# A change to a kernel

A Trainium2 kernel in Tile for eight cores. Each change is traced through the code before it is run; then its result is given, and at the end why.

## The inputs

From the reference program:

~~~python
D_MODEL = 1024
BATCH = 1
SEQ = 1024
DEPTH = 2
N_META = 16
EXPAND = 2
D_INNER = EXPAND * D_MODEL
BLOCK = 128
ROPE_THETA = 10000.0
EPS = 1e-6
NEG_INF = -1e30
MLA_HEADS = 8
MLA_Q_RANK = 384
MLA_KV_RANK = 256
MLA_NOPE = 128
MLA_ROPE = 64
MLA_QK = MLA_NOPE + MLA_ROPE
MLA_V = 128
MLA_WIDTH = MLA_HEADS * MLA_V
SWA_HEADS = 8
SWA_KV_HEADS = 2
SWA_REP = SWA_HEADS // SWA_KV_HEADS
SWA_HEAD_DIM = 128
SWA_WINDOW = 128
SWA_WIDTH = SWA_HEADS * SWA_HEAD_DIM
SWA_KV_WIDTH = SWA_KV_HEADS * SWA_HEAD_DIM
LRU_WIDTH = D_INNER
LRU_BLOCKS = 16
LRU_BLOCK_DIM = LRU_WIDTH // LRU_BLOCKS
LRU_C = 8.0
CONV_WIDTH = 4
CONV_PAD_LEFT = 2
CONV_PAD_RIGHT = 1
EVEN_SPLITS = (MLA_Q_RANK, MLA_KV_RANK, MLA_ROPE, SWA_WIDTH, SWA_KV_WIDTH, SWA_KV_WIDTH, D_INNER)
EVEN_IN = MLA_Q_RANK + MLA_KV_RANK + MLA_ROPE + SWA_WIDTH + 2 * SWA_KV_WIDTH + D_INNER
ODD_SPLITS = (LRU_WIDTH, D_INNER)
ODD_IN = LRU_WIDTH + D_INNER
N_EVEN = (DEPTH + 1) // 2
N_ODD = DEPTH // 2
~~~

The reference program's inputs, by name, type and shape, before any split over the cores:

~~~text
x: bfloat16 [1, 1024, 1024]
meta_tokens: bfloat16 [16, 1024]
norm_g: bfloat16 [2, 1024]
even_w_in: bfloat16 [1, 1024, 4288]
mla_g_q_lat: bfloat16 [1, 384]
mla_g_kv_lat: bfloat16 [1, 256]
mla_w_uq: bfloat16 [1, 384, 8, 192]
mla_w_ukv: bfloat16 [1, 256, 8, 256]
mla_g_qn: bfloat16 [1, 192]
mla_g_kn: bfloat16 [1, 192]
swa_g_qn: bfloat16 [1, 128]
swa_g_kn: bfloat16 [1, 128]
swa_sink: bfloat16 [1, 8]
even_w_out: bfloat16 [1, 2048, 1024]
odd_w_in: bfloat16 [1, 1024, 4096]
lru_conv_w: bfloat16 [1, 4, 2048]
lru_conv_b: bfloat16 [1, 2048]
lru_w_a: bfloat16 [1, 2, 16, 128, 128]
lru_b_a: bfloat16 [1, 2, 2048]
lru_w_x: bfloat16 [1, 2, 16, 128, 128]
lru_b_x: bfloat16 [1, 2, 2048]
lru_lambda: bfloat16 [1, 2, 2048]
odd_w_out: bfloat16 [1, 2048, 1024]
~~~

## The kernel

This version passes the check below. Parts that the changes do not touch are left out, as marked.

~~~python
import numpy as np
import concourse.bass as bass
from concourse import mybir
BF = mybir.dt.bfloat16
FP = mybir.dt.float32
HF = mybir.dt.float16
ACT = mybir.ActivationFunctionType
ALU = mybir.AluOpType
AX = mybir.AxisListType
W8 = ("core_a", "core_b", "hbm")
GROUPS = [list(range(8))]
T = 1040
# ... lines 13 to 33 left out
    cm, sm = cs(64)
# ... lines 35 to 43 left out
def _consts():
# ... lines 45 to 49 left out
    ones = np.ones((128, 128), np.float32)
    perm64 = np.zeros((128, 64), np.float32)
    perm64[r[:64], (r[:64] + 32) % 64] = 1
    dup = np.zeros((128, 128), np.float32)
    dup[r[:64], r[:64]] = 1
    dup[r[:64], r[:64] + 64] = 1
    sel = np.zeros((128, 128), np.float32)
    sel[64] = 192.0
    sel[96] = 192.0
    hf = np.concatenate([ident, ones, perm, perm64, dup, sel], 1).astype(np.float16)
    i = r[:, None]
    j = r[None, :]
    prev = np.where(j >= i, 0.0, -1e30)
# ... lines 63 to 69 stand in the diff
    import contextlib
    te, ve, se, gp, sy = nc.tensor, nc.vector, nc.scalar, nc.gpsimd, nc.sync
    big_np, own_np = _tables()
    con_np = _consts()
    tab_d = nc.inline_tensor(big_np, name="ropetab")
    own_d = nc.inline_tensor(own_np, name="ropeown")
    con_d = nc.inline_tensor(con_np, name="consts")
    pid = nc.partition_id()
    def after(dma, ins_):
        tc.add_manual_dep(
            dma.ins, ins_.ins.name,
            mybir.DependencyInfo(mybir.DependencyClass.Sync, mybir.DependencyReason.DATA), reason="pace")
    LNEXP = "natural_log_exp_and_others"
    with contextlib.ExitStack() as es:
        cst = es.enter_context(tc.sbuf_pool(name="cst", bufs=1))
        esp = contextlib.ExitStack()
        ps = esp.enter_context(tc.tile_pool(name="ps", bufs=1, space=bass.MemoryType.PSUM))
        def pbig(name):
            return ps.tile([128, 1024], FP, name=name, tag="big", bufs=2)
        def pmid(shape, dt=FP, name="mid"):
            return ps.tile(shape, dt, name=name, tag="mid", bufs=2)
        def psw(shape, dt=FP, name="sw"):
            return ps.tile(shape, dt, name=name, tag="sw", bufs=1)
        def psm(shape, dt=FP, name="sm"):
            return ps.tile(shape, dt, name=name, tag="sm", bufs=1)
        es0 = contextlib.ExitStack()
        p0 = es0.enter_context(tc.sbuf_pool(name="p0", bufs=1))
# ... lines 97 to 99 left out
        R_, M_ = slice(0, 1024), slice(1024, 1040)
        se.preload_act_table_set(LNEXP)
        xt = cst.tile([128, 1024], BF, name="xt")
        xm = p0.tile([16, 1024], BF, name="xm", tag="th", bufs=2)
        xm2 = cst.tile([2, 1024], BF, name="xm2")
        con = cst.tile([128, con_np.shape[1]], BF, name="con")
        rowsg = cst.tile([16, 128], BF, name="rowsg")
# ... lines 107 to 113 stand in the diff
        ve.memset(epsc[:], EPS)
# ... lines 115 to 131 stand in the diff
        def row1(r, src, n=1, lo=0, hi=128):
            sy.dma_start(out=rows1[r:r + n, lo:hi], in_=src)
        w_sp = p0.tile([128, 8, 1216], BF, name="w_sp", tag="A")
        win = ins["even_w_in"][0].rearrange("(k p) e -> p k e", p=128)
        for h in range(2):
            ks_ = slice(4 * h, 4 * h + 4)
            sy.dma_start(out=w_sp[:, ks_, 0:704], in_=win[:, ks_, 0:704])
        w_q = p0.tile([128, 8, 128], BF, name="w_q")
# ... lines 140 to 152 stand in the diff
            se.activation(out, tmp, ACT.Exp, scale=-0.5)
        zst = p0.tile([128, 1], FP, name="zst")
        zr = p0.tile([128, 1], FP, name="zr")
        zl = p0.tile([128, 1], FP, name="zl")
        mst = p0.tile([16, 1], FP, name="mst")
        mrs = p0.tile([16, 1], FP, name="mrs")
        mls = p0.tile([16, 1], FP, name="mls")
        junk = p0.tile([128, 1024], BF, name="junk", tag="mpt", bufs=2)
        junk2 = p0.tile([16, 1024], BF, name="junk2", tag="th", bufs=2)
        se.activation(junk[:], xt[:], ACT.Square, accum_out=zst[:])
        ve.tensor_tensor(junk2[:], xm[:], xm[:], ALU.mult)
        ve.tensor_reduce(mst[:], junk2[:], AX.X, ALU.add)
        rstd(zr[:], zst[:], 1024.0, zl[:])
        rstd(mrs[:], mst[:], 1024.0, mls[:])
# ... lines 167 to 170 left out
        for h in range(2):
            hs_ = slice(h * 512, h * 512 + 512)
            ve.scalar_tensor_tensor(zt[:, hs_], xt[:, hs_], zr[:, 0:1], g0b[:, hs_], ALU.mult, ALU.mult)
            zp = pmid([128, 4, 128], HF, name="zps")
            zps.append(zp)
            for k in range(4):
                kk = 4 * h + k
                te.transpose(zp[:, k], zt[:, kk * 128:(kk + 1) * 128], identh)
# ... lines 179 to 184 stand in the diff
                inc = cc.remote_dma_broadcast_einops(o, i, remote_sem=cc.sems[0], **kw)
                cc.wait_inc(cc.sems[0], inc, acquire=[o])
                return cc.last_trigger
        coll(zall[:], zsend[:], "s0", repeat="R p k f -> S p R k f")
        zm = p0.tile([16, 1024], HF, name="zm", tag="th", bufs=2)
        ve.scalar_tensor_tensor(zm[:], xm[:], mrs[:], g0b[0:16], ALU.mult, ALU.mult)
        zpm = psw([128, 8, 16], HF, name="zpm")
        for k in range(8):
            te.transpose(zpm[:, k], zm[:, k * 128:(k + 1) * 128], identh[0:16, 0:16])
        ve.tensor_copy(zc[:, :, 128:144], zpm[:])
        def ld(o, i, a=None):
            d_ = sy.dma_start(out=o, in_=i)
            after(d_, zcopy if a is None else a)
        wuq = p0.tile([128, 3, 192], BF, name="wuq")
# ... lines 199 to 212 stand in the diff
        row1(CB, ins["lru_conv_b"][0].rearrange("(j p) -> j p", p=128), 2)
        row1(BA, ins["lru_b_a"][0].rearrange("d (j p) -> (d j) p", p=128), 4)
        row1(BX, ins["lru_b_x"][0].rearrange("d (j p) -> (d j) p", p=128), 4)
        sink = p0.tile([128, 1], BF, name="sink")
        sy.dma_start(out=sink[:], in_=ins["swa_sink"][0:1, 0:1].to_broadcast([128, 1]))
        SCQ, SKV, SKP, NA = 0, 384, 640, 768
# ... lines 219 to 221 left out
        met = p0.tile([128, 8, 16], HF, name="met")
        kp2 = p0.tile([128, 2, 144], HF, name="kp2")
        cols0 = cst.tile([128, 32], FP, name="cols0")
        rps0 = psm([128, 32], BF, name="rps0")
        te.transpose(rps0[:], rows0[:], identb[0:32, 0:32])
        ve.tensor_copy(cols0[:], rps0[:])
        lps = []
        for col, nb in ((0, 3), (384, 2)):
            lp = pmid([128, nb, 144], name="lp")
# ... lines 231 to 237 left out
            lps.append(sq)
        pp = psm([64, 144], name="pp")
        for k in range(8):
            te.matmul(pp[:], w_sp[:, k, 640:704], zc[:, k], start=k == 0, stop=k == 7)
        stb = pbig("stb")
# ... lines 243 to 245 left out
        def lat_stats(i, nb, dim):
            for b in range(nb):
                te.matmul(lst[i], onesb, lps[2 * i + 1][:, b], start=b == 0, stop=b == nb - 1)
            rstd(rs[:, i], lst[i], dim, rl[:, i])
        def lat_out(i, nb, off, mb):
            lp = lps[2 * i]
# ... lines 252 to 259 stand in the diff
        lat_stats(1, 2, 256.0)
        pab = p0.tile([64, 2, 144], HF, name="pab")
        for q in range(2):
            ve.scalar_tensor_tensor(pab[:, q], pp[:], cols0[0:64, GKR:GKR + 1], town[0:64, 2 + q], ALU.mult, ALU.mult)
        pst = psw([128, 2, 144], name="pst")
        te.matmul(pst[:, 0], onesb[0:64, :], psq[:], start=True, stop=True)
        te.matmul(pst[0:64, 1], identh[0:64, 0:64], pab[:, 0], start=True, stop=False)
        te.matmul(pst[0:64, 1], perm64[0:64, :], pab[:, 1], start=False, stop=True)
        lat_out(0, 3, SCQ, 0)
        ve.tensor_copy(kp2[0:64, 0], pst[0:64, 1])
        ve.tensor_scalar(kp2[64:128, 0], pst[64:128, 0], 1.0 / 192, None, ALU.mult)
# ... lines 271 to 279 stand in the diff
            gp.tensor_scalar(wkf[:, k], wukv[:, k], cols0[:, GKL + k:GKL + k + 1], 1.0, ALU.mult, ALU.mult)
        for k in range(3):
# ... lines 282 to 291 stand in the diff
        qm = psm([128, 16], name="qm")
        for c in range(2):
            for k in range(8):
                te.matmul(qb[:, c * 512:(c + 1) * 512], w_q[:, k], zall[:, 4 * c:4 * c + 4, k, :],
                          start=k == 0, stop=k == 7)
        for k in range(8):
            te.matmul(qm[:], w_q[:, k], zc[:, k, 128:144], start=k == 0, stop=k == 7)
# ... lines 299 to 307 stand in the diff
                te.matmul(kp[:, b], w_sp[:, k, 704 + b * 128:704 + b * 128 + 128], zc[:, k],
# ... lines 309 to 315 stand in the diff
            te.matmul(np1[:], zc[:, k, 0:128], w_sp[:, k, 960:1216], start=k == 0, stop=k == 7)
        te.matmul(kst[:], onesb, sqk[:], start=True, stop=True)
        krs = p0.tile([128, 2, 144], FP, name="krs")
        krl = p0.tile([128, 2, 144], FP, name="krl")
        rstd(krs[:], kst[:], 128.0, krl[:])
        se.copy(sndB[:, SVS:SVS + 256], np1[:])
        kn_ = p0.tile([128, 2, 144], HF, name="kn_")
        ve.scalar_tensor_tensor(kn_[:], kp[:], cols0[:, SGK:SGK + 1], krs[:], ALU.mult, ALU.mult)
        kab = p0.tile([128, 2, 2, 144], HF, name="kab")
        for q in range(2):
            ve.tensor_tensor(kab[:, q], kn_[:], town[:, q:q + 1, :].to_broadcast([128, 2, 144]), ALU.mult)
        np2 = pmid([16, 256], name="np2")
        for k in range(8):
            te.matmul(np2[:], zc[:, k, 128:144], w_sp[:, k, 960:1216], start=k == 0, stop=k == 7)
        se.copy(vsm[:], np2[:])
        kro = pmid([128, 2, 144], name="kro")
        te.matmul(kro[:], identh, kab[:, 0], start=True, stop=False)
# ... lines 333 to 346 stand in the diff
            ld(w0[:, 2 * c:2 * c + 2], w0v[:, 2 * c:2 * c + 2], kcopy)
        w1r = cst.tile([128, 8, 4, 128], BF, name="w1r")
        w1v = ins["odd_w_in"][0].rearrange("(k p) e -> p k e", p=128)
        ld(w1r[:, :, 0:2], w1v[:, :, bass.ds(pid * 256, 256)].rearrange("p k (j f) -> p k j f", j=2), kcopy)
        ld(w1r[:, :, 2:4], w1v[:, :, bass.ds(pid * 256 + 2048, 256)].rearrange("p k (j f) -> p k j f", j=2), kcopy)
        wlr = cst.tile([128, 2, 2, 2, 128], BF, name="wlr")
        for q, nm in enumerate(("lru_w_a", "lru_w_x")):
# ... lines 354 to 434 stand in the diff
            n = 128 if t0 < 8 else 16
            vp = psw([128, 4, 128], name="vp")
            for t in range(t0, t0 + nt):
                for k in range(2):
                    lt = latA[:, t, SKV + k * 128:SKV + k * 128 + 128] if t < 8 else met[:, 3 + k]
                    te.matmul(vp[0:n, t - t0], lt, wkf[:, k, 128:256], start=k == 0, stop=k == 1)
            se.copy(vv[0:n, t0:t0 + nt], vp[0:n, 0:nt])
        tmg = p0.tile([128, T], HF, name="tmg")
        ve.tensor_scalar(tmg[:], tab[:, 2], cols[:, GQR:GQR + 1], None, ALU.mult)
        ve.tensor_tensor(q2T[:, R_], q2p[:], tmg[:, R_], ALU.mult)
        se.activation(sq2[0:64, R_], q2p[0:64], ACT.Square)
        se.activation(sq1[:, M_], mm_[:, 0], ACT.Square)
        se.activation(sq2[0:64, M_], mm_[0:64, 1], ACT.Square)
# ... lines 448 to 474 left out
        ve.scalar_tensor_tensor(spl[:], spl[:], 0.0, ab[:], ALU.max, ALU.add)
        ve.tensor_scalar(spl[:], spl[:], -4.0, None, ALU.mult)
        ve.tensor_scalar(bh[:], cols[:, BA:BA + 8], 0.5, None, ALU.mult)
        pv_ = nc.vector.partition_id()
        g4 = nc.vector.snap(pv_ // 4)
        ksT = p0.tile([128, T], HF, name="ksT")
        vsw = p0.tile([128, 8, 128], HF, name="vsw")
        vsmw = p0.tile([16, 128], HF, name="vsmw")
        ve.tensor_copy(ksT[:, R_].rearrange("p (r f) -> p r f", r=8), latB[:, :, bass.ds(g4 * 128 + SKS, 128)])
        ve.tensor_copy(vsw[:], latB[:, :, bass.ds(g4 * 128 + SVS, 128)])
        ve.tensor_copy(ksT[:, M_], met[:, bass.ds(g4 + 6, 1), :].rearrange("p a f -> p (a f)"))
        ve.tensor_copy(vsmw[:], vsm[:, bass.ds(g4 * 128, 128)])
        nsink = p0.tile([128, 1], FP, name="nsink")
# ... lines 488 to 500 stand in the diff
                ve.tensor_tensor(ys[m][:, t0:t0 + nt, 0:128], o.rearrange("p (s f) -> p s f", s=nt),
                                 gl[:, 0:w].rearrange("p (s f) -> p s f", s=nt), ALU.mult)
            else:
                ve.tensor_tensor(ys[m][:, :, 128:130], o.rearrange("p (s f) -> p s f", s=8),
                                 gl[:, 0:16].rearrange("p (s f) -> p s f", s=8), ALU.mult)
# ... lines 506 to 511 left out
        slv = p0.tile([128, 9], FP, name="slv")
        osb = p0.tile([128, T], FP, name="osb", tag="C")
        st = {}
# ... lines 515 to 520 left out
        def swa_s(t):
            n = 128 if t < 8 else 16
            tc0 = t * 128
            qt = qsT[:, tc0:tc0 + n]
            sc = psw([128, 400], name="sc")
            st["sc", t] = sc
            if t == 8:
                te.matmul(sc[0:n, 0:128], qt, ksT[:, 0:128], start=True, stop=False)
                te.matmul(sc[0:n, 0:128], identb[0:16, 0:16], masks[0:16, 256:384], start=False, stop=True)
                te.matmul(sc[0:n, 128:144], qt, ksT[:, M_], start=True, stop=True)
            else:
                if 0 < t < 7:
                    te.matmul(sc[:, 0:256], qt,
                              ksT[:, R_].rearrange("p (b f) -> p b f", f=128)[:, t - 1:t + 2:2, :],
                              start=True, stop=False)
                    te.matmul(sc[:, 0:256], identb, masks[:, 0:256], start=False, stop=True)
                else:
                    kb = 1 if t == 0 else 6
                    mo = 128 if t == 0 else 0
                    te.matmul(sc[:, 128:256], qt, ksT[:, kb * 128:kb * 128 + 128], start=True, stop=False)
                    te.matmul(sc[:, 128:256], identb, masks[:, mo:mo + 128], start=False, stop=True)
                te.matmul(sc[:, 256:384], qt, ksT[:, tc0:tc0 + 128], start=True, stop=True)
                te.matmul(sc[:, 384:400], qt, ksT[:, M_], start=True, stop=True)
        def swa_max(t):
            n = 128 if t < 8 else 16
            _, lo, hi, _ = kbs_of(t)
            ve.tensor_reduce(smr[0:n, t:t + 1], st["sc", t][0:n, lo:hi], AX.X, ALU.max)
            ve.tensor_scalar(snm[0:n, t:t + 1], smr[0:n, t:t + 1], nscq[0:n, t:t + 1], nsink[0:n, :], ALU.mult, ALU.min)
        def swa_exp(t):
            n = 128 if t < 8 else 16
            _, lo, hi, _ = kbs_of(t)
            pt = p0.tile([128, 400], HF, name="spt", tag="spt", bufs=2)
            st["pt", t] = pt
            se.activation(pt[0:n, lo:hi], st["sc", t][0:n, lo:hi], ACT.Exp, bias=snm[0:n, t:t + 1],
                          scale=scq[0:n, t:t + 1], accum_out=sl_[0:n, t:t + 1])
        def swa_tr(t):
            n = 128 if t < 8 else 16
            kbs, _, _, mcol = kbs_of(t)
            nk = len(kbs)
            pt = st["pt", t]
            ptp = psm([128, 8, 128], HF, name="ptp")
            st["ptp", t] = ptp
            for i, (co, kb) in enumerate(kbs):
                te.transpose(ptp[:, i, 0:n], pt[0:n, co:co + 128], identh[0:n, 0:n])
# ... lines 565 to 570 stand in the diff
            n = 128 if t < 8 else 16
            kbs, _, _, _ = kbs_of(t)
            pts = st["pts", t]
            op_ = st["ptp", t][:, 4:6].rearrange("p a f -> p (a f)").bitcast(FP)
            for i, (co, kb) in enumerate(kbs):
# ... lines 576 to 590 stand in the diff
        nmx = p0.tile([128, 9], FP, name="nmx")
        lsum = p0.tile([128, 3, 9], FP, name="lsum")
        pT = p0.tile([128, 9, T], HF, name="pT", tag="A")
        pm_all = p0.tile([128, 9, 16], HF, name="pm_all")
        ve.memset(nmx[:], 0.0)
        ve.memset(lsum[:], 0.5)
        def mla_meta():
            smm = pmid([128, 9, 16], name="smm")
            for t in range(9):
                n = 128 if t < 8 else 16
                te.matmul(smm[0:n, t], q1T[:, t * 128:t * 128 + n], k1T[:, M_], start=True, stop=False)
                te.matmul(smm[0:n, t], q2T[:, t * 128:t * 128 + n], k2T[:, M_], start=False, stop=True)
            ve.memset(sms[:], 0.0)
# ... lines 604 to 607 left out
        def mla_s(t):
            n = 128 if t < 8 else 16
            ts_ = slice(t * 128, t * 128 + n)
            sb_ = pbig("ms")
            st["sb", t] = sb_
            for c in range(2):
                te.matmul(sb_[0:n, CS[c]], q1T[:, ts_], k1T[:, CS[c]], start=True, stop=False)
            for c in range(2):
                te.matmul(sb_[0:n, CS[c]], q2T[:, ts_], k2T[:, CS[c]], start=False, stop=True)
        def mla_max(t):
            n = 128 if t < 8 else 16
            ve.tensor_reduce(mxr[0:n, t:t + 1], st["sb", t][0:n], AX.X, ALU.max)
            ve.scalar_tensor_tensor(nmx[0:n, t:t + 1], mxr[0:n, t:t + 1], mxm[0:n, t:t + 1], nscm[0:n, t:t + 1],
                                    ALU.max, ALU.mult)
        def mla_exp(t):
            n = 128 if t < 8 else 16
            pt = p0.tile([128, 1024], HF, name="mpt", tag="mpt", bufs=2)
            st["mpt", t] = pt
            se.activation(pt[0:n], st["sb", t][0:n], ACT.Exp, bias=nmx[0:n, t:t + 1], scale=scm[0:n, t:t + 1],
                          accum_out=lsum[0:n, 0, t:t + 1])
        def mla_tr(t):
            n = 128 if t < 8 else 16
            ts_ = slice(t * 128, t * 128 + n)
            tp = pmid([128, 8, 128], HF, name="mtp")
# ... lines 632 to 663 stand in the diff
            gb = st["gb", m]
            for k in range(8):
                te.matmul(gb[:, CS[c]], w_g[:, k, m], zall[:, 4 * c:4 * c + 4, k, :], start=k == 0, stop=k == 7)
            th = p0.tile([128, 512], HF, name="thh", tag="thh", bufs=2)
            se.activation(th[:], gb[:, CS[c]], ACT.Tanh, scale=0.5)
            ve.scalar_tensor_tensor(gs[:, m, CS[c]], th[:], 1.0, gb[:, CS[c]], ALU.add, ALU.mult)
        def gate_meta():
            gm = pmid([128, 2, 16], name="gm")
            for m in range(2):
                for k in range(8):
                    te.matmul(gm[:, m], w_g[:, k, m], zc[:, k, 128:144], start=k == 0, stop=k == 7)
            th = p0.tile([128, 2, 16], HF, name="thm")
# ... lines 676 to 726 stand in the diff
        esp.close()
        ps = es.enter_context(tc.tile_pool(name="ps1", bufs=1, space=bass.MemoryType.PSUM))
        def pbig(name):
            return ps.tile([128, 1024], FP, name=name, tag="big", bufs=2)
        def pmid(shape, dt=FP, name="mid"):
            return ps.tile(shape, dt, name=name, tag="mid", bufs=3)
        def psm(shape, dt=FP, name="sm"):
            return ps.tile(shape, dt, name=name, tag="sm", bufs=1)
        colsg = cst.tile([128, 16], FP, name="colsg")
        rpsg = psm([128, 16], BF, name="rpsg")
        te.transpose(rpsg[:], rowsg[:], identb[0:16, 0:16])
# ... lines 738 to 746 left out
        for k0 in (0, 3, 6):
            nk = min(3, 8 - k0)
# ... lines 749 to 758 left out
        for k0, nk, hp in hps:
# ... lines 760 to 787 left out
        def proj1(b, name):
            pb = pbig(name)
# ... lines 790 to 798 left out
        for j in range(2):
# ... lines 800 to 816 left out
            for d in range(2):
                ths = []
                for q in range(2):
# ... lines 820 to 824 left out
                    th = p1.tile([128, T], HF, name="thl", tag="thl%d" % q, bufs=2)
# ... lines 826 to 848 left out
        for j in range(2):
            gb, gm = proj1(2 + j, "g1")
            th = p1.tile([128, 1024], HF, name="thg", tag="thg", bufs=2)
# ... lines 852 to 873 left out
        sy.dma_start(out=outs[0][0].rearrange("(r p) f -> p r f", p=128), in_=fall[:])
        es1.close()
~~~

## The check

Each version is built for the chip and then run in the instruction-level simulator with its race detector on. The run must end, and the outputs must be finite and agree with the reference within bounds. A version can fail by a data race, a semaphore race, a deadlock, NaN or inf, wrong values, a read of memory that it has not written, or a refusal by the build. The simulator fills memory that was never written with NaN and refuses most reads of bytes that still belong to an earlier tile. Tile gives a tile its slot at its first write; tiles of one tag take their slots in the order in which the code first writes them, while other ready work may be reordered; a deadlock over slots is found when the kernel is built. The race detector takes semaphore waits and drains, with what follows from them, as order. Queue order serves between TensorE's matmuls and transposes, except in the row-tile case below; on another engine it does not order a compute instruction's write after an earlier compute instruction's read, whatever the distance. It also counts as data races, when nothing orders them, two engines on one PSUM bank and 32-partition quadrant, reads included; two matmuls from different row tiles of one tiling mode into one bank and quadrant; and two Pool instructions in which different Q7 cores both read or both write the same 16 partitions, the cores being counted from each operand's start partition. A wait on an engine's compute instruction covers its earlier compute instructions. Most reads of SBUF or PSUM bytes last written under another tensor's name are refused, padding included.

## Change 1, to the kernel above

~~~diff
--- before.py
+++ after.py
@@ -63,7 +63,8 @@
     nxt = np.where(j <= i, 0.0, -1e30)
     mm = np.where(j <= 112 + i, 0.0, -1e30)
     bf = np.concatenate([ident, ones, prev, nxt, mm], 1).astype(ml_dtypes.bfloat16)
-    u = np.concatenate([hf[:, 0:256].view(np.uint16), bf.view(np.uint16), hf[:, 256:].view(np.uint16)], 1)
+    u = np.concatenate([hf[:, 0:256].view(np.uint16), hf[:, 384:448].view(np.uint16), bf.view(np.uint16),
+                        hf[:, 256:384].view(np.uint16), hf[:, 448:].view(np.uint16)], 1)
     return u.view(ml_dtypes.bfloat16)
 def kernel(tc, ins, outs):
     nc = tc.nc
@@ -107,7 +108,7 @@
         rows0 = cst.tile([32, 128], BF, name="rows0")
         rows1 = cst.tile([64, 128], BF, name="rows1")
         g0b = p0.tile([128, 1024], BF, name="g0b", tag="qraw")
-        wrm = p0.tile([128, 512], BF, name="wrm", tag="gl", bufs=2)
+        wrm = p0.tile([128, 512], BF, name="wrm", tag="warm")
         ve.memset(wrm[:], 0.0)
         ve.memset(rows0[:], 0.0)
         epsc = cst.tile([128, 1], FP, name="epsc")
@@ -115,17 +116,17 @@
         gp.memset(rows1[:], 0.0)
         sy.dma_start(out=xt[:], in_=ins["x"][0])
         se.dma_start(out=xm[:], in_=ins["meta_tokens"][:, :])
-        sy.dma_start(out=con[:, 0:512], in_=con_d[:, 0:512])
+        sy.dma_start(out=con[:, 0:576], in_=con_d[:, 0:576])
         se.dma_start(out=g0b[:], in_=ins["norm_g"][0:1, :].to_broadcast([128, 1024]))
-        conh0 = con[:, 0:256].bitcast(HF)
-        identh, onesh = conh0[:, 0:128], conh0[:, 128:256]
-        identb, onesb = con[:, 256:384], con[:, 384:512]
-        masks = con[:, 512:896]
-        conh = con[:, 896:].bitcast(HF)
-        permh, perm64, duph, selh = conh[:, 0:128], conh[:, 128:192], conh[:, 192:320], conh[:, 320:448]
+        conh0 = con[:, 0:320].bitcast(HF)
+        identh, onesh, perm64 = conh0[:, 0:128], conh0[:, 128:256], conh0[:, 256:320]
+        identb, onesb = con[:, 320:448], con[:, 448:576]
+        masks = con[:, 576:960]
+        conh = con[:, 960:].bitcast(HF)
+        permh, duph, selh = conh[:, 0:128], conh[:, 128:256], conh[:, 256:384]
         G1 = 8
-        GQL, GKL, GKR, SGK = 0, 3, 5, 6
-        GQN, GQR, GKN, SGQ = 0, 1, 2, 3
+        GQL, GKL, GKR, SGK, SGQ = 0, 3, 5, 6, 7
+        GQN, GQR, GKN = 0, 1, 2
         CW, CB, BA, BX, LAM = 4, 12, 14, 18, 22
         def row0(r, src, n=1, w=128):
             se.dma_start(out=rows0[r:r + n, 0:w], in_=src)
@@ -140,13 +141,16 @@
         sy.dma_start(out=w_q[:], in_=win[:, :, bass.ds(pid * 128 + 704, 128)])
         row0(GKR, ins["mla_g_kn"][:, 128:192], 1, 64)
         row0(SGK, ins["swa_g_kn"][:, :])
+        row0(SGQ, ins["swa_g_qn"][:, :])
         row0(GQL, ins["mla_g_q_lat"][0].rearrange("(k p) -> k p", p=128), 3)
         row0(GKL, ins["mla_g_kv_lat"][0].rearrange("(k p) -> k p", p=128), 2)
         town = p0.tile([128, 4, 144], HF, name="town")
         sy.dma_start(out=town[:], in_=own_d[bass.ds(pid, 1)].rearrange("o p a f -> (o p) a f"))
         wps = pbig("wps")
-        for i in range(14):
-            te.matmul(wps[:, 0:512], wrm[:, 0:128], wrm[:], start=True, stop=True)
+        def warm(n):
+            for _ in range(n):
+                te.matmul(wps[:, 0:512], wrm[:, 0:128], wrm[:], start=True, stop=True)
+        warm(14)
         def rstd(out, in_, d, tmp):
             p = in_.shape[0]
             se.activation(tmp, in_, ACT.Ln, bias=epsc[0:p, :], scale=1.0 / d)
@@ -179,6 +183,7 @@
         for h in range(2):
             zcopy = ve.tensor_copy(zsend[:, 4 * h:4 * h + 4], zps[h][:])
             se.copy(zc[:, 4 * h:4 * h + 4, 0:128], zps[h][:])
+        warm(9)
         zall = p0.tile([128, 8, 8, 128], HF, name="zall")
         def coll(o, i, stream, **kw):
             with tc.collective(replica_groups=GROUPS, shared_outs=[o], sems=1, stream=stream) as cc:
@@ -199,14 +204,12 @@
         ld(wuq[:], ins["mla_w_uq"][0, :, 0, :].rearrange("(k p) e -> p k e", p=128))
         wukv = p0.tile([128, 2, 256], BF, name="wukv")
         ld(wukv[:], ins["mla_w_ukv"][0, :, 0, :].rearrange("(k p) e -> p k e", p=128))
-        ld(w_sp[:, :, 704:1216], win[:, :, 1728:2240])
-        ld(con[:, 512:], con_d[:, 512:])
+        ld(con[:, 576:], con_d[:, 576:])
         row1(GQN, ins["mla_g_qn"][:, 0:128])
         row1(GQR, ins["mla_g_qn"][:, 128:192], 1, 0, 64)
         row1(GQR, ins["mla_g_qn"][:, 160:192], 1, 64, 96)
         row1(GQR, ins["mla_g_qn"][:, 128:160], 1, 96, 128)
         row1(GKN, ins["mla_g_kn"][:, 0:128])
-        row1(SGQ, ins["swa_g_qn"][:, :])
         sy.dma_start(out=rowsg[:], in_=ins["norm_g"][:, :].rearrange("l (k p) -> (l k) p", p=128))
         row1(LAM, ins["lru_lambda"][0].rearrange("d (j p) -> (d j) p", p=128), 4)
         row1(CW, ins["lru_conv_w"][0].rearrange("t (j p) -> (t j) p", p=128), 8)
@@ -252,8 +255,8 @@
             r3 = rs[:, i:i + 1]
             ve.tensor_tensor(sndA[:, off:off + nb * 128].rearrange("p (b f) -> p b f", b=nb), lp[:, :, 0:128],
                              r3[:, :, 0:128].to_broadcast([128, nb, 128]), ALU.mult)
-            ve.tensor_tensor(met[:, mb:mb + nb], lp[:, :, 128:144],
-                             r3[:, :, 128:144].to_broadcast([128, nb, 16]), ALU.mult)
+            return ve.tensor_tensor(met[:, mb:mb + nb], lp[:, :, 128:144],
+                                    r3[:, :, 128:144].to_broadcast([128, nb, 16]), ALU.mult)
         lat_stats(0, 3, 384.0)
         psq = p0.tile([64, 144], BF, name="psq")
         se.activation(psq[:], pp[:], ACT.Square)
@@ -271,9 +274,16 @@
         ve.scalar_tensor_tensor(kp2[96:128, 0], pst[96:128, 0], 1.0 / 192, kp2[96:128, 0], ALU.mult, ALU.subtract)
         ve.tensor_copy(sndA[:, SKP:SKP + 128], kp2[:, 0, 0:128])
         ve.tensor_copy(met[:, 5], kp2[:, 0, 128:144])
-        lat_out(1, 2, SKV, 3)
+        acopy = lat_out(1, 2, SKV, 3)
+        warm(10)
         latA = p0.tile([128, 8, NA], HF, name="latA")
         coll(latA[:], sndA[:], "s1", repeat="R p f -> S p R f")
+        ld(w_sp[:, :, 704:1216], win[:, :, 1728:2240], acopy)
+        tab = p0.tile([128, 3, T], HF, name="tab", tag="C")
+        ld(tab[:], tab_d[:, :, :], acopy)
+        w_g = p0.tile([128, 8, 2, 128], BF, name="w_g", tag="wg")
+        for m in range(2):
+            ld(w_g[:, :, m], win[:, :, bass.ds(pid * 128 + 2240 + 1024 * m, 128)], acopy)
         wuf = p0.tile([128, 3, 256], HF, name="wuf")
         wkf = p0.tile([128, 2, 256], HF, name="wkf")
         for k in range(2):
@@ -282,10 +292,6 @@
             gp.tensor_scalar(wuf[:, k, 0:192], wuq[:, k], cols0[:, GQL + k:GQL + k + 1], 1.0, ALU.mult, ALU.mult)
         gp.tensor_copy(wuf[:, :, 192:224], wuf[:, :, 160:192])
         gp.tensor_copy(wuf[:, :, 224:256], wuf[:, :, 128:160])
-        cols = cst.tile([128, 64], FP, name="cols")
-        rps1 = psm([128, 64], BF, name="rps1")
-        te.transpose(rps1[:], rows1[:], identb[0:64, 0:64])
-        ve.tensor_copy(cols[:], rps1[:])
         sqq = p0.tile([128, T], BF, name="sqq", tag="sqt", bufs=2)
         qraw = p0.tile([128, T], HF, name="qraw", tag="qraw")
         qb = pbig("qb")
@@ -299,9 +305,88 @@
         for c in range(2):
             cs_ = slice(c * 512, c * 512 + 512)
             se.activation(sqq[:, cs_], qb[:, cs_], ACT.Square)
-            ve.tensor_scalar(qraw[:, cs_], qb[:, cs_], cols[:, SGQ:SGQ + 1], None, ALU.mult)
+            ve.tensor_scalar(qraw[:, cs_], qb[:, cs_], cols0[:, SGQ:SGQ + 1], None, ALU.mult)
         se.activation(sqq[:, M_], qm[:], ACT.Square)
-        ve.tensor_scalar(qraw[:, M_], qm[:], cols[:, SGQ:SGQ + 1], None, ALU.mult)
+        ve.tensor_scalar(qraw[:, M_], qm[:], cols0[:, SGQ:SGQ + 1], None, ALU.mult)
+        def qstats(out, sqs):
+            ve.memset(out[:], 1.0)
+            for t in range(9):
+                n = 128 if t < 8 else 16
+                for i, (s_, pr) in enumerate(sqs):
+                    te.matmul(out[0:n, t:t + 1], s_[0:pr, t * 128:t * 128 + n], onesb[0:pr, 0:1],
+                              start=i == 0, stop=i == len(sqs) - 1)
+        def qscale(nsc, sc, ss, d):
+            tmp = p0.tile([128, 9], FP, name="qsl", tag="qsl", bufs=2)
+            rstd(sc[:], ss[:], float(d), tmp[:])
+            ve.tensor_scalar(nsc[:], sc[:], -float(d) ** -0.5, None, ALU.mult)
+            ve.tensor_scalar(sc[:], sc[:], float(d) ** -0.5, None, ALU.mult)
+        ssq = psm([128, 9], name="ssq")
+        qstats(ssq, [(sqq, 128)])
+        scq = p0.tile([128, 9], FP, name="scq")
+        nscq = p0.tile([128, 9], FP, name="nscq")
+        qscale(nscq, scq, ssq, 128)
+        cols = cst.tile([128, 64], FP, name="cols")
+        rps1 = psm([128, 64], BF, name="rps1")
+        te.transpose(rps1[:], rows1[:], identb[0:64, 0:64])
+        ve.tensor_copy(cols[:], rps1[:])
+        mm_ = psm([128, 5, 16], name="mm_")
+        k1p = pbig("k1p")
+        for c in range(2):
+            for k in range(2):
+                te.matmul(k1p[:, c * 512:c * 512 + 512], wkf[:, k, 0:128],
+                          latA[:, 4 * c:4 * c + 4, SKV + k * 128:SKV + k * 128 + 128], start=k == 0, stop=k == 1)
+        for k in range(2):
+            te.matmul(mm_[:, 2], wkf[:, k, 0:128], met[:, 3 + k], start=k == 0, stop=k == 1)
+        te.matmul(mm_[:, 3], duph, met[:, 5], start=True, stop=True)
+        ksq = p0.tile([128, T], BF, name="ksq", tag="sqt", bufs=2)
+        rkb = p0.tile([128, T], FP, name="rkb", tag="D")
+        rkl = p0.tile([128, T], FP, name="rkl")
+        k1T = p0.tile([128, T], HF, name="k1T")
+        k2T = p0.tile([128, T], HF, name="k2T")
+        q1T = p0.tile([128, T], HF, name="q1T")
+        q2T = p0.tile([128, T], HF, name="q2T")
+        sq1 = p0.tile([128, T], BF, name="sq1", tag="sqt", bufs=2)
+        sq2 = p0.tile([128, T], BF, name="sq2", tag="th", bufs=2)
+        CS = (slice(0, 512), slice(512, 1024))
+        for c in range(2):
+            se.activation(ksq[:, CS[c]], k1p[:, CS[c]], ACT.Square)
+        se.activation(ksq[:, M_], mm_[:, 2], ACT.Square)
+        def uq(i, co):
+            pb = pbig("uq")
+            for c in range(2):
+                for k in range(3):
+                    te.matmul(pb[:, CS[c]], wuf[:, k, co:co + 128],
+                              latA[:, 4 * c:4 * c + 4, k * 128:k * 128 + 128], start=k == 0, stop=k == 2)
+            for k in range(3):
+                te.matmul(mm_[:, i], wuf[:, k, co:co + 128], met[:, k], start=k == 0, stop=k == 2)
+            return pb
+        q1p = uq(0, 0)
+        rkp = [pmid([128, 512], name="rkp") for c in range(2)]
+        for c in range(2):
+            te.matmul(rkp[c][:], onesb, ksq[:, CS[c]], start=True, stop=False)
+            te.matmul(rkp[c][:], selh, latA[:, 4 * c:4 * c + 4, SKP:SKP + 128], start=False, stop=True)
+        te.matmul(mm_[:, 4], onesb, ksq[:, M_], start=True, stop=False)
+        te.matmul(mm_[:, 4], selh, met[:, 5], start=False, stop=True)
+        for c in range(2):
+            se.activation(rkl[:, CS[c]], rkp[c][:], ACT.Ln, bias=epsc[:], scale=1.0 / 192)
+        se.activation(rkl[:, M_], mm_[:, 4], ACT.Ln, bias=epsc[:], scale=1.0 / 192)
+        for c in range(2):
+            se.activation(rkb[:, CS[c]], rkl[:, CS[c]], ACT.Exp, scale=-0.5)
+        se.activation(rkb[:, M_], rkl[:, M_], ACT.Exp, scale=-0.5)
+        ve.tensor_scalar(q1T[:, R_], q1p[:], cols[:, GQN:GQN + 1], None, ALU.mult)
+        se.activation(sq1[:, R_], q1p[:], ACT.Square)
+        k2p = []
+        for c in range(2):
+            k2 = pmid([128, 512], name="k2p")
+            k2p.append(k2)
+            te.matmul(k2[:], duph, latA[:, 4 * c:4 * c + 4, SKP:SKP + 128], start=True, stop=True)
+        for c in range(2):
+            ve.scalar_tensor_tensor(k1T[:, CS[c]], k1p[:, CS[c]], cols[:, GKN:GKN + 1], rkb[:, CS[c]], ALU.mult, ALU.mult)
+        q2p = uq(1, 128)
+        for c in range(2):
+            ve.tensor_tensor(k2T[:, CS[c]], k2p[c][:], rkb[:, CS[c]], ALU.mult)
+        ve.scalar_tensor_tensor(k1T[:, M_], mm_[:, 2], cols[:, GKN:GKN + 1], rkb[:, M_], ALU.mult, ALU.mult)
+        ve.tensor_tensor(k2T[:, M_], mm_[:, 3], rkb[:, M_], ALU.mult)
         kp = pmid([128, 2, 144], name="kp")
         for b in range(2):
             for k in range(8):
@@ -309,7 +394,7 @@
                           start=k == 0, stop=k == 7)
         sqk = p0.tile([128, 2, 144], BF, name="sqk")
         se.activation(sqk[:], kp[:], ACT.Square)
-        kst = psm([128, 2, 144], name="kst")
+        kst = pmid([128, 2, 144], name="kst")
         vsm = p0.tile([16, 256], HF, name="vsm")
         np1 = psw([128, 256], name="np1")
         for k in range(8):
@@ -333,14 +418,8 @@
         te.matmul(kro[:], permh, kab[:, 1], start=False, stop=True)
         kcopy = ve.tensor_copy(sndB[:, SKS:SKS + 256].rearrange("p (b f) -> p b f", b=2), kro[:, :, 0:128])
         ve.tensor_copy(met[:, 6:8], kro[:, :, 128:144])
-        tab = p0.tile([128, 3, T], HF, name="tab", tag="C")
-        ld(tab[:, 0:2], tab_d[:, 0:2, :])
         latB = p0.tile([128, 8, NB], HF, name="latB")
         coll(latB[:], sndB[:], "s2", repeat="R p f -> S p R f")
-        w_g = p0.tile([128, 8, 2, 128], BF, name="w_g", tag="wg")
-        for m in range(2):
-            ld(w_g[:, :, m], win[:, :, bass.ds(pid * 128 + 2240 + 1024 * m, 128)], kcopy)
-        ld(tab[:, 2], tab_d[:, 2, :], kcopy)
         w0 = cst.tile([128, 16, 1024], BF, name="w0")
         w0v = ins["even_w_out"][0].rearrange("(k p) f -> p k f", p=128)
         for c in range(8):
@@ -354,81 +433,6 @@
             for d in range(2):
                 ld(wlr[:, q, d], ins[nm][0, d].rearrange("j p e -> p j e"), kcopy)
         ld(xm2[:], ins["meta_tokens"][bass.ds(pid * 2, 2), :], kcopy)
-        def qstats(out, sqs):
-            ve.memset(out[:], 1.0)
-            for t in range(9):
-                n = 128 if t < 8 else 16
-                for i, (s_, pr) in enumerate(sqs):
-                    te.matmul(out[0:n, t:t + 1], s_[0:pr, t * 128:t * 128 + n], onesb[0:pr, 0:1],
-                              start=i == 0, stop=i == len(sqs) - 1)
-        def qscale(nsc, sc, ss, d):
-            tmp = p0.tile([128, 9], FP, name="qsl", tag="qsl", bufs=2)
-            rstd(sc[:], ss[:], float(d), tmp[:])
-            ve.tensor_scalar(nsc[:], sc[:], -float(d) ** -0.5, None, ALU.mult)
-            ve.tensor_scalar(sc[:], sc[:], float(d) ** -0.5, None, ALU.mult)
-        ssq = psm([128, 9], name="ssq")
-        qstats(ssq, [(sqq, 128)])
-        scq = p0.tile([128, 9], FP, name="scq")
-        nscq = p0.tile([128, 9], FP, name="nscq")
-        qscale(nscq, scq, ssq, 128)
-        mm_ = psm([128, 5, 16], name="mm_")
-        k1p = pbig("k1p")
-        for c in range(2):
-            for k in range(2):
-                te.matmul(k1p[:, c * 512:c * 512 + 512], wkf[:, k, 0:128],
-                          latA[:, 4 * c:4 * c + 4, SKV + k * 128:SKV + k * 128 + 128], start=k == 0, stop=k == 1)
-        for k in range(2):
-            te.matmul(mm_[:, 2], wkf[:, k, 0:128], met[:, 3 + k], start=k == 0, stop=k == 1)
-        te.matmul(mm_[:, 3], duph, met[:, 5], start=True, stop=True)
-        ksq = p0.tile([128, T], BF, name="ksq", tag="sqt", bufs=2)
-        rkb = p0.tile([128, T], FP, name="rkb", tag="D")
-        rkl = p0.tile([128, T], FP, name="rkl")
-        k1T = p0.tile([128, T], HF, name="k1T")
-        k2T = p0.tile([128, T], HF, name="k2T")
-        q1T = p0.tile([128, T], HF, name="q1T")
-        q2T = p0.tile([128, T], HF, name="q2T")
-        sq1 = p0.tile([128, T], BF, name="sq1", tag="sqt", bufs=2)
-        sq2 = p0.tile([128, T], BF, name="sq2", tag="th", bufs=2)
-        CS = (slice(0, 512), slice(512, 1024))
-        for c in range(2):
-            se.activation(ksq[:, CS[c]], k1p[:, CS[c]], ACT.Square)
-        se.activation(ksq[:, M_], mm_[:, 2], ACT.Square)
-        def uq(i, co):
-            pb = pbig("uq")
-            for c in range(2):
-                for k in range(3):
-                    te.matmul(pb[:, CS[c]], wuf[:, k, co:co + 128],
-                              latA[:, 4 * c:4 * c + 4, k * 128:k * 128 + 128], start=k == 0, stop=k == 2)
-            for k in range(3):
-                te.matmul(mm_[:, i], wuf[:, k, co:co + 128], met[:, k], start=k == 0, stop=k == 2)
-            return pb
-        q1p = uq(0, 0)
-        rkp = [pmid([128, 512], name="rkp") for c in range(2)]
-        for c in range(2):
-            te.matmul(rkp[c][:], onesb, ksq[:, CS[c]], start=True, stop=False)
-            te.matmul(rkp[c][:], selh, latA[:, 4 * c:4 * c + 4, SKP:SKP + 128], start=False, stop=True)
-        te.matmul(mm_[:, 4], onesb, ksq[:, M_], start=True, stop=False)
-        te.matmul(mm_[:, 4], selh, met[:, 5], start=False, stop=True)
-        for c in range(2):
-            se.activation(rkl[:, CS[c]], rkp[c][:], ACT.Ln, bias=epsc[:], scale=1.0 / 192)
-        se.activation(rkl[:, M_], mm_[:, 4], ACT.Ln, bias=epsc[:], scale=1.0 / 192)
-        for c in range(2):
-            se.activation(rkb[:, CS[c]], rkl[:, CS[c]], ACT.Exp, scale=-0.5)
-        se.activation(rkb[:, M_], rkl[:, M_], ACT.Exp, scale=-0.5)
-        ve.tensor_scalar(q1T[:, R_], q1p[:], cols[:, GQN:GQN + 1], None, ALU.mult)
-        se.activation(sq1[:, R_], q1p[:], ACT.Square)
-        k2p = []
-        for c in range(2):
-            k2 = pmid([128, 512], name="k2p")
-            k2p.append(k2)
-            te.matmul(k2[:], duph, latA[:, 4 * c:4 * c + 4, SKP:SKP + 128], start=True, stop=True)
-        for c in range(2):
-            ve.scalar_tensor_tensor(k1T[:, CS[c]], k1p[:, CS[c]], cols[:, GKN:GKN + 1], rkb[:, CS[c]], ALU.mult, ALU.mult)
-        q2p = uq(1, 128)
-        for c in range(2):
-            ve.tensor_tensor(k2T[:, CS[c]], k2p[c][:], rkb[:, CS[c]], ALU.mult)
-        ve.scalar_tensor_tensor(k1T[:, M_], mm_[:, 2], cols[:, GKN:GKN + 1], rkb[:, M_], ALU.mult, ALU.mult)
-        ve.tensor_tensor(k2T[:, M_], mm_[:, 3], rkb[:, M_], ALU.mult)
         vv = p0.tile([128, 9, 128], HF, name="vv")
         for t0 in (0, 4, 8):
             nt = 4 if t0 < 8 else 1
@@ -488,13 +492,17 @@
         ve.tensor_scalar(nsink[:], sink[:], -1.0, None, ALU.mult)
         ys = [cst.tile([128, 8, 130], BF, name="ys%d" % m) for m in range(2)]
         gs = p0.tile([128, 2, T], HF, name="gs")
-        def epi(m, t0, nt, linv, o, lb):
+        def epi_a(t0, nt, linv):
             n = 128 if t0 < 8 else 16
             dg = p0.tile([128, 4, 128], HF, name="dg", tag="dg", bufs=2)
             ve.tensor_tensor(dg[0:n, 0:nt, 0:n], identh[0:n, 0:n].unsqueeze(1).to_broadcast([n, nt, n]),
                              linv[0:n, t0:t0 + nt].unsqueeze(2).to_broadcast([n, nt, n]), ALU.mult)
-            w = nt * n
-            te.matmul(lb[:, 0:w], onesh[0:n, :], dg[0:n, 0:nt, 0:n], start=True, stop=True)
+            return dg
+        def epi_b(t0, nt, dg, lb):
+            n = 128 if t0 < 8 else 16
+            te.matmul(lb[:, 0:nt * n], onesh[0:n, :], dg[0:n, 0:nt, 0:n], start=True, stop=True)
+        def epi_c(m, t0, nt, o, lb):
+            w = nt * (128 if t0 < 8 else 16)
             gl = p0.tile([128, 512], HF, name="gl", tag="gl", bufs=2)
             ve.scalar_tensor_tensor(gl[:, 0:w], lb[:, 0:w], 0.5, gs[:, m, t0 * 128:t0 * 128 + w], ALU.mult, ALU.mult)
             if t0 < 8:
@@ -565,6 +573,7 @@
             te.transpose(ptp[0:16, 3, 0:n], pt[0:n, mcol:mcol + 16], identh[0:n, 0:n])
             pts = p0.tile([128, 4, 128], HF, name="pts", tag="pts", bufs=2)
             st["pts", t] = pts
+            st["trc", t] = nk
             ve.tensor_copy(pts[:, 0:nk, 0:n], ptp[:, 0:nk, 0:n])
             ve.tensor_copy(pts[0:16, 3, 0:n], ptp[0:16, 3, 0:n])
         def swa_pv(t):
@@ -576,15 +585,20 @@
                 te.matmul(op_[:, 0:n], vsw[:, kb], pts[:, i, 0:n], start=i == 0, stop=False)
             te.matmul(op_[:, 0:n], vsmw[:], pts[0:16, 3, 0:n], start=False, stop=True)
             se.copy(osb[:, t * 128:t * 128 + n], op_[:, 0:n])
-        def swa_end():
+        def swa_end0():
             ve.tensor_scalar(ssk[:], snm[:], nsink[:], None, ALU.subtract)
             se.activation(ssk[:], ssk[:], ACT.Exp)
+        def swa_end1():
             ve.tensor_tensor(slv[:], sl_[:], ssk[:], ALU.add)
             ve.reciprocal(slv[:], slv[:])
-            for t0 in (0, 4, 8):
-                nt = 4 if t0 < 8 else 1
-                w = nt * (128 if t0 < 8 else 16)
-                epi(1, t0, nt, slv, osb[:, t0 * 128:t0 * 128 + w], psm([128, 512], name="lbs"))
+            st["sdg"] = epi_a(0, 4, slv), epi_a(4, 4, slv)
+        def swa_end2(t0):
+            nt = 4 if t0 < 8 else 1
+            w = nt * (128 if t0 < 8 else 16)
+            dg = st["sdg"][t0 // 4] if t0 < 8 else epi_a(8, 1, slv)
+            lb = psw([128, 512], name="lbs")
+            epi_b(t0, nt, dg, lb)
+            epi_c(1, t0, nt, osb[:, t0 * 128:t0 * 128 + w], lb)
         sms = p0.tile([128, 9, 16], FP, name="sms")
         mxm = p0.tile([128, 9], FP, name="mxm")
         mxr = p0.tile([128, 9], FP, name="mxr")
@@ -632,32 +646,40 @@
             for kb in range(8):
                 te.transpose(tp[:, kb, 0:n], st["mpt", t][0:n, kb * 128:kb * 128 + 128], identh[0:n, 0:n])
             ve.tensor_copy(pT[:, 0:4, ts_], tp[:, 0:4, 0:n])
-            se.copy(pT[:, 4:8, ts_], tp[:, 4:8, 0:n])
+            st["tp", t] = tp
+        def mla_hi(t):
+            n = 128 if t < 8 else 16
+            se.copy(pT[:, 4:8, t * 128:t * 128 + n], st["tp", t][:, 4:8, 0:n])
         def grp(t0):
             return (16, 1) if t0 == 8 else (128, 2)
-        def mla_pv1(t0):
+        def grp_a(t0):
+            n, nt = grp(t0)
+            g_ = slice(t0, t0 + nt)
+            ve.tensor_tensor(sms[0:n, g_], sms[0:n, g_], nmx[0:n, g_].unsqueeze(2).to_broadcast([n, nt, 16]), ALU.add)
+            se.activation(pm_all[0:n, g_], sms[0:n, g_], ACT.Exp)
+        def grp_b(t0):
             n, nt = grp(t0)
             w = n * nt
             g_ = slice(t0, t0 + nt)
             cs_ = slice(t0 * 128, t0 * 128 + w)
-            ve.tensor_tensor(sms[0:n, g_], sms[0:n, g_], nmx[0:n, g_].unsqueeze(2).to_broadcast([n, nt, 16]), ALU.add)
-            se.activation(pm_all[0:n, g_], sms[0:n, g_], ACT.Exp)
-            ve.tensor_reduce(lsum[0:n, 1, g_], pm_all[0:n, g_], AX.X, ALU.add)
             tpm = pmid([16, 4, 128], HF, name="tpm")
             for t in range(t0, t0 + nt):
                 te.transpose(tpm[:, t - t0, 0:n], pm_all[0:n, t], identh[0:n, 0:n])
-            ve.tensor_copy(pT[0:16, 8, cs_].rearrange("p (a f) -> p a f", a=nt), tpm[:, 0:nt, 0:n])
+            ve.tensor_reduce(lsum[0:n, 1, g_], pm_all[0:n, g_], AX.X, ALU.add)
             ve.tensor_tensor(lsum[0:n, 2, g_], lsum[0:n, 0, g_], lsum[0:n, 1, g_], ALU.add)
             ve.reciprocal(lsum[0:n, 2, g_], lsum[0:n, 2, g_])
-        def mla_pv2(t0):
+            ve.tensor_copy(pT[0:16, 8, cs_].rearrange("p (a f) -> p a f", a=nt), tpm[:, 0:nt, 0:n])
+            st["dg", t0] = epi_a(t0, nt, lsum[:, 2])
+        def grp_c(t0):
             n, nt = grp(t0)
             w = n * nt
             cs_ = slice(t0 * 128, t0 * 128 + w)
-            op_ = pmid([128, 256], name="opm")
+            op_ = pmid([128, 512], name="opm")
+            epi_b(t0, nt, st["dg", t0], op_[:, 256:512])
             for kb in range(8):
                 te.matmul(op_[:, 0:w], vv[:, kb], pT[:, kb, cs_], start=kb == 0, stop=False)
             te.matmul(op_[:, 0:w], vv[0:16, 8], pT[0:16, 8, cs_], start=False, stop=True)
-            epi(0, t0, nt, lsum[:, 2], op_[:, 0:w], psw([128, 512], name="lbm"))
+            epi_c(0, t0, nt, op_[:, 0:w], op_[:, 256:512])
         def gate(m, c):
             if c == 0:
                 st["gb", m] = pbig("gb")
@@ -676,51 +698,61 @@
             se.activation(th[:], gm[:], ACT.Tanh, scale=0.5)
             ve.scalar_tensor_tensor(gs[:, :, M_], th[:], 1.0, gm[:], ALU.add, ALU.mult)
         yr = [cst.tile([128, 8, 130], BF, name="yr%d" % m) for m in range(2)]
+        def swa_step(j, mid):
+            if 0 < j <= 9:
+                swa_pv(j - 1)
+            if j < 8:
+                swa_s(j + 1)
+                swa_max(j + 1)
+            mid()
+            if j < 9:
+                swa_tr(j)
+            if j < 8:
+                swa_exp(j + 1)
         swa_s(0)
         swa_max(0)
         swa_exp(0)
-        fill = [lambda: gate(0, 0), lambda: gate(0, 1), lambda: gate(1, 0), lambda: gate(1, 1)]
         for j in range(4):
-            fill[j]()
-            swa_tr(j)
-            swa_s(j + 1)
-            swa_max(j + 1)
-            swa_exp(j + 1)
-            swa_pv(j)
+            swa_step(j, lambda: gate(j // 2, j % 2))
         gate_meta()
         mla_meta()
         order = [8, 0, 1, 2, 3, 4, 5, 6, 7]
-        mla_s(8)
-        mla_max(8)
-        mla_exp(8)
-        j = 4
+        for t in order[0:2]:
+            mla_s(t)
+            mla_max(t)
+        mla_exp(order[0])
+        grp_a(8)
         for i, t in enumerate(order):
-            if i < 8:
-                mla_s(order[i + 1])
-                mla_max(order[i + 1])
-            if j < 8:
-                swa_tr(j)
-                swa_s(j + 1)
-            mla_tr(t)
-            if i < 8:
-                mla_exp(order[i + 1])
-            if j < 8:
-                swa_max(j + 1)
-                swa_exp(j + 1)
-                swa_pv(j)
-            elif j == 8:
-                swa_tr(8)
-                swa_pv(8)
-            elif j == 9:
-                swa_end()
+            def mid():
+                if i < 8:
+                    mla_exp(order[i + 1])
+                mla_tr(t)
+                if i < 7:
+                    mla_s(order[i + 2])
+                    mla_max(order[i + 2])
+                mla_hi(t)
+            swa_step(4 + i, mid)
+            if i == 0:
+                grp_b(8)
+            elif i == 1:
+                grp_c(8)
+            elif i % 2 == 0:
+                grp_b(t - 1)
+            elif i > 2:
+                grp_c(t - 2)
+            if i % 2 == 1 and i < 8:
+                grp_a(t)
+            if i == 5:
+                swa_end0()
+            elif i == 6:
+                swa_end1()
+                swa_end2(0)
+            elif i == 7:
+                swa_end2(4)
+                swa_end2(8)
                 coll(yr[1][:], ys[1][:], "s0", rearrange="R p S f -> S p R f")
-            j += 1
-            if t == 8:
-                mla_pv1(8)
-                mla_pv2(8)
-            elif t in (1, 3, 5, 7):
-                mla_pv1(t - 1)
-                mla_pv2(t - 1)
+        se.preload_act_table_set(LNEXP)
+        grp_c(6)
         esm.close()
         coll(yr[0][:], ys[0][:], "s1", rearrange="R p S f -> S p R f")
         es0.close()
~~~

### Trace

1. The hunks in order.
 - `_consts`: column order changes; perm64 moves to columns 256 to 319.
 - `wrm`: tag "gl" becomes tag "warm".
 - First `con` load is 576 columns; views are re-cut; SGQ moves from rows1 row 3 to rows0 row 7.
 - `row0(SGQ, ...)` added; the warm-up matmuls become `warm(n)`, with later calls `warm(9)` and `warm(10)` into `wps` (tag "big").
 - `w_sp[:, :, 704:1216]`, `tab` and `w_g` loads move behind `acopy`, which `lat_out` now returns.
 - `rps1`/`cols`, `qstats`, `ssq`, and the k1/q1/k2/q2 projections move ahead of the `kp` section; `kst` goes from "sm" to "mid".
 - `epi` splits into `epi_a`, `epi_b`, `epi_c` (tags "dg", "gl").
 - `swa_end` splits in three; its `lbs` goes from "sm" to "sw".
 - `mla_tr` loses its ACT copy to `mla_hi`; `mla_pv1/2` become `grp_a/b/c`; `opm` grows to 512 columns and holds lb too.
 - The main loop is re-pipelined; `se.preload_act_table_set(LNEXP)` added.

2. Constants. hf holds ident 0:128, ones 128:256, perm 256:384, perm64 384:448, dup 448:576, sel 576:704. The new array gives hf ident and ones at 0:256, perm64 256:320, the five bf blocks 320:960, perm 960:1088, dup 1088:1216, sel 1216:1344. The views are `perm64 = conh0[:, 256:320]`, `identb = con[:, 320:448]`, `onesb = con[:, 448:576]`, `masks = con[:, 576:960]`, and within `con[:, 960:]` perm, dup, sel at 0, 128, 256. All agree, and the two loads 0:576 and 576: cover every column.

3. SGQ. rows0 rows 0-2, 3-4, 5, 6 are taken, so row 7 is free. `qraw` reads `cols0[:, SGQ:SGQ + 1]`, column 7 of the transposed rows0, and cols0 is copied long before qb. rows1 row 3 now receives no DMA; is it then NaN in the transpose? `gp.memset(rows1[:], 0.0)` fills it, and the surviving printed reads of cols use columns 0, 1, 2 and 14 up.

4. warm. Does a longer-lived `wps` starve "big" (bufs=2)? First writes run wps, stb, qb, k1p, uq, uq. `warm(10)` precedes qb in the code, so the slot of wps is free after its last matmul, and that of stb after the Ln of `lat_stats(1, 2, 256.0)`; qb takes one of the two. These matmuls are on TensorE only, same row tile, start and stop set, and nobody reads wps. The cost is 1 KiB per partition of SBUF; the whole total cannot be formed from the printed lines.

5. Moved loads. `ld(w_sp[:, :, 704:1216], ..., acopy)` is written before the first reader, the kp matmuls. `tab` precedes `tmg`; `w_g` precedes `gate`. acopy is a VectorE instruction whose inputs are lp and rs, with no dependence on these DMAs, so there is no cycle. rows1 loads stay ahead of them on SP, so rps1 does not wait on acopy through SP. osb shares tag "C" with tab and is still first written in `swa_pv`, after tab's printed reader.

6. Tag "sm" (bufs=1) is rps0, pp, qm, ssq, rps1, mm_. qm is released by the `qraw[:, M_]` read, ssq by the Ln in `qscale`, rps1 by the cols copy; each release precedes the next first write. Does mm_, live across the kp section, block something there? kst was the "sm" tile in that section and now is `pmid`; np1 is "sw", np2 and kro are "mid". Nothing waits on mm_.

7. Tag "mid" (bufs=2): lp, lp, rkp, rkp, k2p, k2p, kp, kst, np2, kro. The k2p slots need the two Ln reads of rkp; kp and kst need k2T; np2 can take whichever of kst and kp is free first. kst is freed by the Ln in `rstd`, kp by `kn_`, and neither depends on np2. kro needs kab, which needs kn_. No circle.

8. "big" in the moved block: q1p takes qb's slot after qraw and sqq; q2p takes k1p's after `ksq` and `k1T`, both in code before `uq(1, 128)`. k1T needs rkb, which needs rkp, issued on TensorE earlier than q2p. "sqt" (bufs=2): sqq is read by qstats before sq1 is written. All moved readers have producers: wkf, wuf, met 0 to 5, latA and cols.

9. Collectives. s2 now follows work that needs latA. Every core sends s1 from sndA before any wait on latA, and sndA depends only on s0, so the cores cannot wait on one another in a ring.

10. SWA steps by hand. `swa_step(0)`: s(1), max(1), gate, tr(0), exp(1). s(1) needs the single "sw" slot: sc(0) was released by swa_exp(0). Step 1: pv(0), s(2), tr(1), exp(2); ptp(1) takes "sm" after the osb copy of op_(0). Step 7: exp(8). Step 8: pv(7), tr(8). Step 9 (i=5): pv(8). swa_end0 at i=5 has all snm; swa_end2(0) at i=6 has all osb. The sequence is complete.

11. MLA steps. Before the loop s(8), s(0) use both big slots and exp(8) frees one. At i=0: exp(0), tr(8), s(1) into sb(8)'s slot. At i=4: exp(4), tr(3), s(5) into sb(3)'s slot, whose exp ran at i=3. At i=8: tr(7) only. `mpt` holds two: exp of order[i+1] reuses the buffer that tr of order[i-1] read.

12. Groups. grp_a(8) before the loop, grp_b(8) at 0, grp_c(8) at 1. grp_a(0) at i=1 has nmx 0 and 1 (max(1) at i=0); grp_b(0) at i=2 has exp(0) and exp(1); grp_c(0) at i=3 has pT 0 and 1. Pair 4: a at i=5, b at i=6, c at i=7. Pair 6: a at 7 (max(7) at i=6), b at 8, c after the loop, with tr(7) at i=8. Nine columns are covered.

13. Does "dg" (bufs=2) deadlock? At i=6 grp_b(4) writes dg A, read only at i=7; then swa_end1 writes B and C. That is three live tiles for two slots. C's first write on VectorE waits for a slot. B is read by the `epi_b` of swa_end2(0), a TensorE matmul that needs only B and a free "sw" slot, sc(8) being released at i=3. Ahead of it on TensorE are tr(5), s(7) and the tpm transposes, all fed by ScalarE and VectorE work coded before C. So B is released without C.

14. If C instead had to take A's slot, the reader is grp_c(4). Ahead of it on TensorE is tr(6), whose "mid" slot comes from tp(5), and opm's comes from tpm(4); both are released by copies coded before swa_end1. mpt(6) was written at i=6. No circle either way. The next tiles, D (t0=8) and E (pair 6), follow after C and A are read.

15. opm with lb in one bank. `epi_b(..., op_[:, 256:512])` finishes its group (start and stop) before the pv group's start clears the bank's bits. By the Trainium skill's PSUM page clearing touches bits, not data, so lb survives. pv writes 0:256, lb 256:512. VectorE's gl read of lb comes after the pv matmuls in code, and Tile orders two engines on one bank within a tensor. gl is in SBUF, so each VectorE instruction in `epi_c` has one PSUM input. For t0=8 the K=16 operands start at partition 0, the same start as the K=128 ones.

16. mla_hi. VectorE reads tp[:, 0:4] and ACT tp[:, 4:8] in one bank; the same tensor, so they are serialized. "mid" alternates tp with tpm or opm: at i=3 opm(0) takes the slot of tpm(0), released by the pT copy at i=2. Fine.

17. The end: swa_end2(4) and (8) write the rest of ys[1] before its collective at i=7; grp_c(6) finishes ys[0] before s1. The table preload only changes the ACT tables, and the remaining printed work before the collective has no ACT.

18. Weighing: the riskiest new access is the third dg tile at i=6, closed by the `te.matmul(lb...)` of swa_end2(0), which frees B independently of C. The other risk is the shared opm bank, closed by the completed lb group. Space rises by 1 KiB against an unseen total. No fault is found; the forecast is a pass.

Verdict before the run: it passes the check (chance of passing: 80 in 100).

### Result

The version passed the check.

## Why change 1 passed

A near version deadlocked:

~~~text
concourse.bass_interp.DeadlockException: Deadlock detected!
Tile kst_503 (needed by I-514, InstMatmult from kernel.py::402) is waiting for a slot of tag 'sm' of pool 'ps' (bufs=1); all of that tag's slots are held by mm__417.
If the tiles on a line above must be live at the same time, raise bufs= for their tag or give some of them another tag.
Core 0, ins I-517, InstActivation from kernel.py::156 deadlocked waiting for instruction I-514, InstMatmult from kernel.py::402 to complete in instruction I-517
Core 0, ins I-518, InstActivation from kernel.py::157 deadlocked waiting for instruction I-517, InstActivation from kernel.py::156 to complete in instruction I-518
[cut]
~~~

From that version to this one:

~~~diff
--- before.py
+++ after.py
@@ -309,8 +309,4 @@
         se.activation(sqq[:, M_], qm[:], ACT.Square)
         ve.tensor_scalar(qraw[:, M_], qm[:], cols0[:, SGQ:SGQ + 1], None, ALU.mult)
-        cols = cst.tile([128, 64], FP, name="cols")
-        rps1 = psm([128, 64], BF, name="rps1")
-        te.transpose(rps1[:], rows1[:], identb[0:64, 0:64])
-        ve.tensor_copy(cols[:], rps1[:])
         def qstats(out, sqs):
             ve.memset(out[:], 1.0)
@@ -330,4 +326,8 @@
         nscq = p0.tile([128, 9], FP, name="nscq")
         qscale(nscq, scq, ssq, 128)
+        cols = cst.tile([128, 64], FP, name="cols")
+        rps1 = psm([128, 64], BF, name="rps1")
+        te.transpose(rps1[:], rows1[:], identb[0:64, 0:64])
+        ve.tensor_copy(cols[:], rps1[:])
         mm_ = psm([128, 5, 16], name="mm_")
         k1p = pbig("k1p")
@@ -395,5 +395,5 @@
         sqk = p0.tile([128, 2, 144], BF, name="sqk")
         se.activation(sqk[:], kp[:], ACT.Square)
-        kst = psm([128, 2, 144], name="kst")
+        kst = pmid([128, 2, 144], name="kst")
         vsm = p0.tile([16, 256], HF, name="vsm")
         np1 = psw([128, 256], name="np1")
~~~

The place most easily broken was the single slot of tag "sm". The change moves the k1/q1/k2/q2 projections ahead of the `kp` section, so `mm_ = psm([128, 5, 16], name="mm_")` is already written when the key statistics are computed. It stays live until the later printed reads `se.activation(sq1[:, M_], mm_[:, 0], ACT.Square)` and `sq2[0:64, M_]` from `mm_[0:64, 1]`, both coded after the whole `kp` block.

With `kst = psm(...)`, the kst matmul would wait for mm_'s slot. The message names exactly that: kst "is waiting for a slot of tag 'sm' of pool 'ps' (bufs=1)", held by `mm__417`. Of the activations the message lists next, the first waits on that matmul and the second on the first. That mm_'s readers in turn sit behind the kst chain on ScalarE is likely, from code order; the cut message does not show that link.

The passing line is `kst = pmid([128, 2, 144], name="kst")`. The other hunk moves rps1 and cols from before `ssq` to after `qscale`; both places are ahead of mm_, so it does not touch the wait that the message reports. In "mid" (bufs=2) the slots before it are the k2p tiles, freed by the `k2T` products. kp takes one and kst the other, and np2 and kro follow once `rstd` and `kn_` have read them. In the original kernel mm_ was written after the kst section, so "sm" was free there. The rule, one tag sharing `bufs` slots, is from the message and the code.

On a chip. No chip run of this version is shown, and a pass in the simulator leaves that open.

The trace in hindsight. The forecast was right. Steps 6 and 7 decided it: step 6 asks whether mm_, live across the kp section, blocks anything, and closes on kst being `pmid`; step 7 walks "mid" to kro.

Step 8 holds on recount: first writes there run wps, stb, qb, k1p, q1p, q2p, and the reads that free a slot for each are coded before it, though the printed code does not fix which of two free slots a tile takes.

Two steps are false in a detail that the result does not turn on. Step 1 says that `rps1`/`cols` move ahead of the `kp` section, but they already stood ahead of it, before `sqq`, and move later, to after `qscale`. Step 9 says that "sndA depends only on s0", but the printed parts of its chain read zc, which the core fills from its own zps and zpm, and not zall, which s0 delivers; its conclusion stands.

The pass settles the dg question of steps 13 and 14, the shared opm bank of step 15 and the untotalled space of step 4.

To carry over. When a block that writes a long-lived tile is moved earlier, list every tile of the same tag now first written between that write and the tile's last read; with bufs=1, if the last read cannot come before such a tile is used, the tile needs another tag or the tag a larger bufs=.
